# A change to a kernel

A Trainium2 kernel in raw Bass. Each change is traced through the code before it is run; then its result is given, and at the end why.

## The inputs

From the reference program:

~~~python
D_MODEL = 1024
BATCH = 1
SEQ = 256
DEPTH = 2
D_MIX = D_MODEL
MLA_HEADS = 8
NOPE_DIM = 64
ROPE_DIM = 32
V_DIM = 64
QK_DIM = NOPE_DIM + ROPE_DIM
Q_RANK = 256
KV_RANK = 128
MLA_WIDTH = MLA_HEADS * V_DIM
LRU_WIDTH = D_MIX - MLA_WIDTH
LRU_BLOCKS = 8
LRU_BLOCK = LRU_WIDTH // LRU_BLOCKS
CONV_WIDTH = 4
LRU_C = 8.0
IN_SPLITS = (Q_RANK, Q_RANK + KV_RANK, Q_RANK + KV_RANK + ROPE_DIM,
             Q_RANK + KV_RANK + ROPE_DIM + LRU_WIDTH)
IN_COLS = Q_RANK + KV_RANK + ROPE_DIM + 2 * LRU_WIDTH
D_FF = 2816
N_EXPERTS = 8
TOP_K = 2
D_FF_EXPERT = 3584
N_DENSE = (DEPTH + 1) // 2
N_MOE = DEPTH // 2
ROPE_THETA = 10000.0
Q_BLOCK = 128
EPS = 1e-6
kernel_name = "hymba_mla_rglru_moe_adaln_trunk"
~~~

The reference program's inputs, by name, type and shape:

~~~text
x: float32 [1, 256, 1024]
c: float32 [1, 1024]
positions: int32 [1, 256]
w_ada: float32 [2, 2, 1024, 3072]
b_ada: float32 [2, 2, 3072]
norm_gain: float32 [2, 2, 1024]
w_in: float32 [2, 1024, 1440]
latent_gain: float32 [2, 384]
w_q_up: float32 [2, 256, 768]
w_kv_up: float32 [2, 128, 1024]
q_gain: float32 [2, 96]
k_gain: float32 [2, 96]
conv_w: float32 [2, 4, 512]
conv_b: float32 [2, 512]
w_a: float32 [2, 8, 64, 64]
b_a: float32 [2, 512]
w_x: float32 [2, 8, 64, 64]
b_x: float32 [2, 512]
lru_lambda: float32 [2, 512]
out_gain: float32 [2, 1024]
w_out: float32 [2, 1024, 1024]
ffn_w_gate: float32 [1, 1024, 2816]
ffn_w_up: float32 [1, 1024, 2816]
ffn_w_down: float32 [1, 2816, 1024]
router_w: float32 [1, 1024, 8]
moe_w_gate: float32 [1, 8, 1024, 3584]
moe_w_up: float32 [1, 8, 1024, 3584]
moe_w_down: float32 [1, 8, 3584, 1024]
~~~

## The kernel

This version passes the check below. Parts that the changes do not touch are left out, as marked.

~~~python
from contextlib import ExitStack
import numpy as np
import concourse.bass as bass
from concourse import mybir
from concourse.alu_op_type import AluOpType as ALU
F32 = mybir.dt.float32
F32R = mybir.dt.float32r
I32 = mybir.dt.int32
U32 = mybir.dt.uint32
ACT = mybir.ActivationFunctionType
AX = mybir.AxisListType.X
P = 128
# ... lines 13 to 17 left out
EFT = 4
SLOTS = 7
SPLITS = 3
# ... lines 21 to 25 left out
def trunk(nc, x_in, c_in, pos_in, w_ada, b_ada, norm_gain, w_in, latent_gain, w_q_up, w_kv_up, q_gain, k_gain,
          conv_w, conv_b, w_a, b_a, w_x, b_x, lru_lambda, out_gain, w_out, ffn_gate, ffn_up, ffn_down,
          router_w, moe_gate, moe_up, moe_down, out):
    _, SEQ, D = x_in.shape
    DEPTH = w_ada.shape[0]
    IN_COLS = w_in.shape[2]
# ... lines 32 to 43 left out
    NE = router_w.shape[2]
    D_FFE = moe_gate.shape[3]
    LAT = Q_RANK + KV_RANK + ROPE
    NT = SEQ // P
    KD = D // P
# ... lines 49 to 57 left out
    with ExitStack() as ctx:
        def sb(name, cols, dt=F32):
            return ctx.enter_context(nc.sbuf_tensor(name, [P, cols], dt))
# ... lines 61 to 65 left out
        def sem(name):
            if name not in sems:
                sems[name] = ctx.enter_context(nc.semaphore(name))
            return sems[name]
        ps = ctx.enter_context(nc.psum_tensor("ps", [P, 8, 512], F32))
        PIECE = KD * EW
        HALFP = PIECE // 2
        arena = sb("arena", SLOTS * PIECE)
# ... lines 74 to 79 left out
        F, Fr = two_views("F", 3724)
        ident = sb("ident", P)
# ... lines 82 to 84 left out
        ones = sb("ones", P)
        zero = sb("zero", 2)
        iota = sb("iota", SEQ + 1)
        colA = sb("colA", 126)
        colB = sb("colB", 96)
        adav = sb("adav", 4 * 24)[:, :].rearrange("p (a n) -> p a n", a=4)
        adaA = sb("adaA", 4 * KD)[:, :].rearrange("p (a n) -> p a n", a=4)
        cact = sb("cact", KD)
        hb = sb("hb", 16)
        m2ls = sb("m2ls", 2 * LT)
        st = sb("st", 48)
        rs = sb("rs", 48)
        mx = sb("mx", 2 * H)
        den = sb("den", 2 * H)
        mark = sb("mark", 16)
        posm = sb("posm", NT * NE)[:, :].rearrange("p (t e) -> p t e", t=NT)
# ... lines 101 to 106 stand in the diff
        wl = splitr[:, SPLITS * HALFP:].rearrange("p (s n) -> p s n", s=SPLITS)
        tokens, tokensr = two_views("tokens", 3 * D)
        def part(buf, at, *dims):
            n = int(np.prod(dims))
            v = buf[:, at:at + n]
            if len(dims) == 1:
                return v
            names = "abcd"[:len(dims)]
            return v.rearrange(f"p ({' '.join(names)}) -> p {' '.join(names)}",
                               **{k: d for k, d in zip(names[1:], dims[1:])})
        xn = part(F, 0, NT, D)
        gr = part(F, 0, LT, SEQ)
        cT = part(F, 1024, 3, SEQ)
        xp = part(F, 1792, LT, SEQ + TAPS - 1)
        maskr = part(Fr, 2828, P)
        mask = part(F, 2956, P)
# ... lines 123 to 140 left out
        cn = part(work, 12800, NT, LAT)
# ... lines 142 to 154 left out
        f_tg = part(F, 0, FT * SEQ)
        f_hid = part(F, FT * SEQ, FT * SEQ)
        hh = part(tokensr, 0, KD, SEQ)
        hl = hTr
        fh = part(tokensr, KD * SEQ, 2, FT * SEQ)
        fl = part(Fr, 2 * FT * SEQ, 2, FT * SEQ)
        hTh = part(tokensr, 0, KD, P)
        hTl = part(tokensr, KD * P, KD, P)
        fTs = part(tokensr, 2 * KD * P, 2, EFT * P)
        hnat = part(F, 0, NT, D)
        e_tg = part(F, 2048, EW)
        e_hid = part(F, 2560, EW)
        fTs_last = part(Fr, 2048, 2, EFT * P)
# ... lines 168 to 175 stand in the diff
        rowbuf = part(work, 12800, 512)
        cpad = part(work, 17728, KD, 63)
        pick = part(work, 18232, 8)
        gacc = lq.rearrange("p i n -> p (i n)")
        ynat = hT[:, 0:KD // 2, :].rearrange("p k n -> p (k n)")
        moe_gate_acc = part(tokens, 2 * D, D)
        moe_gate_bias = tokens[0:1, 0:D]
        gate_row = hT[:, KD // 2:KD, :].rearrange("p k n -> p (k n)")
        pos_i = sb("pos_i", NT, I32)
        pos_f = sb("pos_f", NT)
# ... lines 186 to 189 left out
        SPLIT0, TOKENS = CELLS, CELLS + 2 * SPLITS * HALFP // CELL
        def place(cell, cols):
            if cell < CELLS:
                return arena[:, cell * CELL:cell * CELL + cols]
            if cell < TOKENS:
                return split[:, (cell - SPLIT0) * CELL:(cell - SPLIT0) * CELL + cols]
            return tokens[:, 0:cols]
# ... lines 197 to 215 left out
        GATE = (((0, 1, 1, 2 * D), (1, 1, 2, 2 * D), (2, 1, TOKENS, 2 * D), (3, 1, 5, 2 * D), (4, 1, 6, 2 * D),
# ... lines 217 to 256 left out
        NP = len(pieces)
        HP = 2 * NP
# ... lines 259 to 263 left out
        for kind, a, i, cell, _ in fills:
# ... lines 265 to 267 left out
        for kind, a, i, cell, _ in late:
# ... lines 269 to 271 left out
        def fill_sem(cell):
            return sem("small_in" if cell is None else f"place{cell}_in")
        def late_sem(cell):
            return sem(f"late{cell}_in")
        def wait_fill(eng, kind, a, i):
            cell, value = landed[kind, a, i]
            eng.wait_ge(late_sem(cell) if (kind, a) == ("ada", 2) else fill_sem(cell), value)
            return cell
# ... lines 280 to 307 left out
        def bank2(b, n=2):
            return ps[:, b:b + n, :].rearrange("p b n -> p (b n)")
# ... lines 310 to 319 left out
        def _(sp):
# ... lines 321 to 333 left out
            for n, (kind, a, i, cell, waits) in enumerate(fills):
# ... lines 335 to 349 left out
                if kind == "ada":
                    w = ada_cols(a)
                    sp.dma_start(place(cell, w), w_ada[a // 2, a % 2, i * P:(i + 1) * P, 0:w]).then_inc(s, 16)
# ... lines 353 to 375 left out
            def rest(p, e, n0, n1):
                for i in range(n0, n1):
                    n = i + (pieces[min(i + 1, NP - 1)] == ("d", 0))
                    if pieces[i] != ("d", 0):
                        sp.wait_ge(sem("w_lo"), p * HP + 2 * (n - SLOTS) + 2)
# ... lines 381 to 395 left out
        def _(pool):
            g = nc.gpsimd
            g.memset(ident[:, :], 0.0).then_inc(sem("g0"), 1)
# ... lines 399 to 415 left out
            for l in range(DEPTH):
# ... lines 417 to 423 left out
                g.memset(wbd[:, 0, :, :], 0.0).then_inc(sem("pad"), 1)
                g.memset(wbd[:, 1, :, :], 0.0).then_inc(sem("pad"), 1)
                g.memset(xp[:, :, 0:TAPS - 1], 0.0).then_inc(sem("pad"), 1)
# ... lines 427 to 432 stand in the diff
                        if kind == "gate":
                            dst, src = gate_piece(a, k)
                            g.dma_start(dst, src).then_inc(sem("late_gate_in"), 16)
                            continue
                        if kind == "bias":
                            g.dma_start(ffn_gate_bias, b_ada[0, 1, 2 * D:].unsqueeze(0))\
                                .then_inc(sem("late_bias_in"), 16)
                            continue
                        g.dma_start(place(cell, 3 * D), w_ada[a // 2, a % 2, k * P:(k + 1) * P, :])\
                            .then_inc(late_sem(cell), 16)
# ... lines 443 to 453 stand in the diff
            pool.wait_ge(sem("meta"), 1)
# ... lines 455 to 464 stand in the diff
            tr = nc.tensor.transpose
            def ada_rows(k):
                w = place(wait_fill(pe, "ada", 0, k), 2 * D)
                for r in range(4):
                    last = mm(ps[32 * r:32 * r + 32, 7, :], cpad[:, k, 31 - r:63 - r], w[:, 512 * r:512 * r + 512],
                              start=k == 0, stop=k == KD - 1, skip_group_check=True)
                last.then_inc(sem("ada_row"), 1)
            def row_columns(rows, bank):
                for i in range(4):
                    last = mm(ps[:, bank, 8 * i:8 * i + 8], rows[:, i * P:(i + 1) * P], pick, start=True, stop=True)
                return last
            def ada_columns(acc, js, bank, last_step):
                pe.wait_ge(sem("ada_step"), last_step)
                for j in js:
                    last = mm(ps[:, bank, j:j + 96], acc[:, j * P:(j + 1) * P], ones[:, 0:96],
                              start=True, stop=True)
                return last
            def ada_reduce(acc, n, bank, last_step):
                ada_columns(acc, range(n), bank, last_step).then_inc(sem("ada_red"), 1)
            def norm_transposes():
                for t in range(NT):
                    pe.wait_ge(sem("xn"), t + 1)
                    for j in range(KD):
                        last = tr(ps[:, j // 2, (j % 2) * SEQ + t * P:(j % 2) * SEQ + (t + 1) * P],
                                  xn[:, t, j * P:(j + 1) * P], ident[:, :])
                last.then_inc(sem("xT_ps"), 1)
            def gate_row_sums(acc, bank):
                for half in range(2):
                    last = mm(ps[:, bank + half, :], ones[:, :], acc[:, 512 * half:512 * half + 512], start=True, stop=True)
                last.then_inc(sem("grow_ps"), 1)
            def tile_transposes(n, t):
                pe.wait_ge(sem("xn"), 2 * n + t + 1)
                for j in range(KD):
# ... lines 498 to 503 stand in the diff
            def mixer(l):
                if l == 0:
                    pe.wait_ge(sem("cpad"), 2)
                    for k in range(4):
                        ada_rows(k)
                if l == 0:
# ... lines 510 to 517 stand in the diff
                    tile_transposes(2, 0)
# ... lines 519 to 526 stand in the diff
                def latents(t, k):
                    return mm(ps[:, 4 + t, 0:LAT], hT[:, k, t * P:(t + 1) * P], win(k, 0, LAT),
                              start=(k == 0), stop=(k == KD - 1), skip_group_check=True)
                def recurrent(which, k):
                    b0 = (6, 0)[which]
                    for i in range(LT):
                        c0 = LAT + which * LRU + i * P
                        last = mm(ps[:, b0 + i // 2, (i % 2) * SEQ:(i % 2 + 1) * SEQ], win(k, c0, c0 + P),
# ... lines 535 to 548 stand in the diff
                        last = recurrent(0, k)
                    if i == 3:
                        last.then_inc(sem("rec_ps"), 1)
                        pe.wait_ge(sem("cn"), 2 * l + 2)
                        if l == 0:
                            pe.wait_ge(sem("gate_ok"), 1)
                        for c in range(3):
                            for t in range(NT):
                                last = tr(ps[:, 2 + c // 2, (c % 2) * SEQ + t * P:(c % 2) * SEQ + (t + 1) * P],
                                          cn[:, t, c * P:(c + 1) * P], ident[:, :])
# ... lines 559 to 602 left out
                for half in range(2):
                    mm(ps[:, 4 + half, :].rearrange("p (h n) -> p h n", h=4), identr[:, :], four, start=True, stop=False,
                       skip_group_check=True)
# ... lines 606 to 615 left out
                for b in range(4):
                    bank = (6, 7, 0, 1)[b]
# ... lines 618 to 624 left out
                pe.wait_ge(sem("xr"), l + 1)
# ... lines 626 to 662 left out
                parts = [part(place(wait_fill(pe, "wout", l, i), 3 * D), 0, 3, D) for i in range(3)]
# ... lines 664 to 675 left out
                for t in range(NT):
                    for i in range(LT):
                        last = mm(ps[:, 3, t:t + 1], la[:, i, t * P:(t + 1) * P], ones[:, 0:1],
# ... lines 679 to 685 left out
                        project(t, half, LT, 2 * t + half)
            def dense():
                tile_transposes(1, 0)
# ... lines 689 to 694 stand in the diff
                    mm(out_, h, xl, start=False, stop=False, skip_group_check=True)
                    return mm(out_, lo, xh, start=False, stop=last_, skip_group_check=True)
                def down_triple(out_, xh, xl, at, first, last_):
                    b, c0 = at
                    h, lo = wh[:, b, c0:c0 + 512], wl[:, b, c0:c0 + 512]
                    mm(out_, xh, h, start=first, stop=False, skip_group_check=True)
                    mm(out_, xh, lo, start=False, stop=False, skip_group_check=True)
                    return mm(out_, xl, h, start=False, stop=last_, skip_group_check=True)
                for n, (kind, c) in enumerate(units):
                    if n == len(units) - 1:
# ... lines 705 to 707 left out
                        ada_reduce(place(0, 3 * D), 2 * KD, 0, step["ada", 2, KD - 1])
                    pe.wait_ge(sem("f_lo"), n + 1)
                    if kind == "d":
                        pe.wait_ge(sem("fl"), c + 1)
                        for t in range(NT):
                            for half in range(2):
# ... lines 714 to 718 left out
                                if c == CHUNKS - 1 and (t, half) != (NT - 1, 1):
                                    last.then_inc(sem("down_ps"), 1)
# ... lines 721 to 724 left out
                    for f in range(FT):
                        for k in range(KD):
                            if n == 0 and f == 0 and k % 4 == 0:
                                pe.wait_ge(sem("hl"), NT + k // 4 + 1)
                            last = triple(ps[:, 2 * (c % 2) + (kind == "u"), f * SEQ:(f + 1) * SEQ],
                                          (n % SPLITS, k * FW + f * P), hh[:, k, :], hl[:, k, :], k == 0, k == KD - 1)
                    last.then_inc(sem("f_wused"), 1)
            def experts():
                def logits(t):
                    for k in range(KD):
                        last = mm(ps[:, 2 + t, 0:NE], hT[:, k, t * P:(t + 1) * P], rw[:, k, :],
                                  start=(k == 0), stop=(k == KD - 1))
                    last.then_inc(sem("lg_ps"), 1)
                tile_transposes(3, 0)
                for i in range(SPLITS):
# ... lines 740 to 746 stand in the diff
                    tile_ready(3, t)
                    logits(t)
                for t in range(NT):
                    for j in range(KD):
                        last = tr(ps[:, 4 + 2 * t + j // 4, (j % 4) * P:(j % 4 + 1) * P], hT[:, j, t * P:(t + 1) * P],
                                  ident[:, :])
                    last.then_inc(sem("hnat_ps"), 1)
                pe.wait_ge(sem("chosen"), 1)
                both = rs[:, 0:NT * NE]
                first = rs[:, 0:NE].unsqueeze(1).broadcast_to([P, 2, NE])
                mm(ps[:, 2, 0:2 * NE], tri, both, start=True, stop=False, skip_group_check=True)
                mm(ps[:, 2, NE:3 * NE].rearrange("p (a e) -> p a e", a=2), ones[:, :], first, start=False, stop=False,
                   skip_group_check=True)
                mm(ps[:, 2, 2 * NE:3 * NE], ones[:, :], rs[:, NE:2 * NE], start=False, stop=True, skip_group_check=True)\
# ... lines 761 to 765 left out
                pe.wait_ge(sem("gate_row"), 2)
# ... lines 767 to 778 left out
            def slot_rows(p):
                pe.wait_ge(sem("sel"), p + 1)
                for t in range(NT):
                    last = mm(ps[:, 7, 0:1], sel[:, t, :], w_row[:, t, 1:2], start=(t == 0), stop=(t == NT - 1))
                last.then_inc(sem("row_ps"), 1)
            def turn_rows(p):
                pe.wait_ge(sem("hrow"), 16 * p)
                for k in range(KD):
                    last = tr(ps[:, 2 + k // 4, (k % 4) * P:(k % 4 + 1) * P], hrow[:, k * P:(k + 1) * P], ident[:, :])
                    if k % 4 == 3:
                        last.then_inc(sem("gath_ps"), 1)
            def weights(p):
                for t in range(NT):
                    tr(ps[:, 7, t * P:(t + 1) * P], sel[:, t, :], ident[:, :])
                for t in range(NT):
# ... lines 794 to 810 stand in the diff
                    for half in range(2):
                        mm(ps[:, 2 - 2 * t + half, :], swT[:, t * P:(t + 1) * P],
                           ynat[:, half * 512:(half + 1) * 512], start=True, stop=True)\
                            .then_inc(sem("last_ps"), 1)
            def one_pass(p):
                def triple(out_, xh, xl, at, n, first, last_):
                    b, c0 = at
                    h, lo = wh[:, b, c0:c0 + n], wl[:, b, c0:c0 + n]
                    mm(out_, xh, h, start=first, stop=False, skip_group_check=True)
                    mm(out_, xh, lo, start=False, stop=False, skip_group_check=True)
                    return mm(out_, xl, h, start=False, stop=last_, skip_group_check=True)
                for j in range(HP):
                    kind, c = pieces[j // 2]
# ... lines 824 to 851 stand in the diff
                        turn_rows(p + 1)
                    if j in turn_after:
                        c = turn_after[j]
                        pe.wait_ge(sem("e_hid"), p * ECHUNKS + c + 1)
                        if c == 1:
                            pe.wait_ge(sem("swT"), p + 1)
                        if c == 5:
                            pe.wait_ge(sem("slot_row"), p + 1)
                        for f in range(EFT):
                            last = tr(ps[:, 6 + c % 2, f * P:(f + 1) * P], e_hid[:, f * P:(f + 1) * P], ident[:, :])
# ... lines 862 to 866 left out
            tr(ps[:, 0, 0:126], rowsA[0:126, :], ident[0:126, 0:126])
            tr(ps[0:QK, 0, 224:228], rowsC[0:4, :], ident[0:4, 0:4])
            tr(ps[:, 0, P:P + 96], rowsB[0:96, :], ident[0:96, 0:96]).then_inc(sem("cols_ps"), 1)
# ... lines 870 to 877 left out
        def _(act):
# ... lines 879 to 916 left out
            A(identr[:, :], ident[:, :], ACT.Copy).then_inc(sem("a_set"), 1)
            A(maskr, mask, ACT.Copy).then_inc(sem("a_set"), 1)
# ... lines 919 to 931 left out
            def norm(n):
# ... lines 933 to 938 left out
                A(rowbuf, ps[:, 7, :], ACT.Copy).then_inc(sem("row_sb"), 1)
# ... lines 940 to 945 left out
            def mixer(l):
                norm(2 * l)
                for t in range(NT):
                    act.wait_ge(sem("cn"), 2 * l + t + 1)
# ... lines 950 to 956 left out
                A(xp[:, :, TAPS - 1:], bank2(6).rearrange("p (i n) -> p i n", i=LT), ACT.Copy).then_inc(sem("xp"), 1)
# ... lines 958 to 963 left out
                A(gr, bank2(0).rearrange("p (i n) -> p i n", i=LT), ACT.Copy).then_inc(sem("rec_sb"), 1)
# ... lines 965 to 979 left out
                def turned_q(t, bq):
                    act.wait_ge(sem("qkT_ps"), 4 * l + 2 * t + 1)
                    A(qT[0:QK, :, t * P:(t + 1) * P], ps[0:QK, bq:bq + 2, :].rearrange("p b (h n) -> p (b h) n", h=4),
                      ACT.Copy, scale=gainc[0:QK, 4 + l:5 + l]).then_inc(sem("qT"), 1)
# ... lines 984 to 998 left out
                def exps(n, buf, b0, keys, at, heads):
                    act.wait_ge(sem("nmax"), 3 * l + n + 1)
                    per = 512 // keys
# ... lines 1002 to 1011 left out
                A(PT[:, 1, 4:8, :].rearrange("p h n -> p (h n)"), ps[:, 0, :], ACT.Copy).then_inc(sem("pT_a"), 1)
# ... lines 1013 to 1043 left out
                if l == 0:
                    act.wait_ge(sem("ffn_g0_in"), 16)
                    act.wait_ge(sem("wout_done"), 4)
                    A(wh[:, 0, :], unit("g", 0), ACT.Copy).then_inc(sem("f_hi"), 1)
                else:
                    act.wait_ge(sem("piece0_in"), 16)
                    act.wait_ge(sem("wout_done"), 12)
                    A(wh[:, 0, :], piece_half(0), ACT.Copy).then_inc(sem("w_hi"), 1)
            def dense():
                def high(n):
                    kind, c = units[n]
                    act.wait_ge(sem(f"ffn_{kind}{c % 3}_in"), 16 * (c // 3 + 1))
                    if n >= SPLITS:
# ... lines 1057 to 1062 stand in the diff
                        act.wait_ge(sem(ready), tile_count(1, t))
                        A(hh[:, 4 * half:4 * half + 4, t * P:(t + 1) * P], hT[:, 4 * half:4 * half + 4, t * P:(t + 1) * P],
                          ACT.Copy).then_inc(sem("hh"), 1)
                high(1)
                high(2)
                for n, (kind, c) in enumerate(units):
                    if kind == "u":
# ... lines 1070 to 1072 left out
                        A(fh[:, c % 2, :], f_hid, ACT.Copy).then_inc(sem("fh"), 1)
                    if n + SPLITS < len(units):
                        high(n + SPLITS)
                act.wait_ge(sem("grow_ps"), 2)
                A(gacc, bank2(2), ACT.Copy).then_inc(sem("gate_row"), 1)
            def experts():
                norm(3)
                high(0, 1)
                for t in range(NT):
                    act.wait_ge(sem("hnat_ps"), t + 1)
                    A(hnat[:, t, :], bank2(4 + 2 * t), ACT.Copy).then_inc(sem("hnat"), 1)
                act.wait_ge(sem("grow_ps"), 4)
                A(gate_row, bank2(0), ACT.Copy).then_inc(sem("gate_row"), 1)
# ... lines 1086 to 1090 left out
                passes = act.value_load(meta[0:1, COUNT:COUNT + 1], min_val=NE, max_val=2 * NE)
                with act.Fori(0, passes) as p:
                    one_pass(p)
            def high(p, j):
# ... lines 1095 to 1097 left out
                act.wait_ge(sem("w_used"), p * HP + j + 1)
                A(wh[:, j % SPLITS, :], piece_half(j), ACT.Copy).then_inc(sem("w_hi"), 1)
            def high_h(p):
                for half in range(2):
                    act.wait_ge(sem("gath_ps"), 2 * p + half + 1)
                    A(hTh[:, half * 4:half * 4 + 4, :].rearrange("p k n -> p (k n)"), ps[:, 2 + half, :], ACT.Copy)\
# ... lines 1104 to 1114 stand in the diff
                    if j in silu_after:
                        c = silu_after[j]
                        act.wait_ge(sem("w_used"), p * HP + j + 1 + SPLITS)
                        A(e_tg, ps[:, 2 * (c % 2), :], ACT.Tanh, scale=0.5).then_inc(sem("e_tanh"), 1)
                    if j in turn_after:
                        act.wait_ge(sem("fT_ps"), p * ECHUNKS + turn_after[j] + 1)
                        A(fT_parts(turn_after[j])[0], ps[:, 6 + turn_after[j] % 2, :], ACT.Copy)\
# ... lines 1122 to 1124 left out
                    high(p, j + SPLITS)
# ... lines 1126 to 1132 left out
        def _(dve):
            v = nc.vector
            chain = [0]
            def link(ins):
                chain[0] += 1
                ins.then_inc(sem("dve"), 1)
                dve.wait_ge(sem("dve"), chain[0])
            roots = [0]
            def steps(kind, a, ks):
                for k in ks:
                    n = step[kind, a, k]
                    if kind == "ada":
                        w = place(wait_fill(dve, "ada", a, k), ada_cols(a))
                        acc = place((0, TOKENS, 0, TOKENS)[a], ada_cols(a))
                    else:
# ... lines 1148 to 1151 left out
                        k0, _, cell, at = [g for g in GATE[a] if g[0] <= k][-1]
# ... lines 1153 to 1243 left out
            def gate_broadcast(a, bank):
                dve.wait_ge(sem("grow_ps"), a + 1)
                dve.wait_ge(sem("bias_in"), 16 * (a // 2 + 1))
                v.tensor_tensor(gate_home(a), bank2(bank), gate_home(a), ALU.add).then_inc(sem("gate_ok"), 1)
# ... lines 1248 to 1267 left out
            def down_update(t, half):
                if (t, half) == (NT - 1, 1):
                    dve.wait_ge(sem("f_wused"), len(units))
                else:
                    dve.wait_ge(sem("down_ps"), 2 * t + half + 1)
                cols = slice(512 * half, 512 * half + 512)
# ... lines 1274 to 1279 left out
            def bc(col, n):
                return col.unsqueeze(2).broadcast_to([P, col.shape[1], n])
# ... lines 1282 to 1296 left out
            def mixer(l):
# ... lines 1298 to 1309 left out
                for t in range(NT):
                    dve.wait_ge(sem("lat_ps"), 2 * l + t + 1)
                    v.tensor_copy(cn[:, t, :], ps[:, 4 + t, 0:LAT]).then_inc(sem("cn"), 1)
                dve.wait_ge(sem("cn"), 2 * l + 2)
# ... lines 1314 to 1333 left out
                def taps(ws):
                    for w in ws:
# ... lines 1336 to 1341 left out
                        else:
                            last.then_inc(sem("xr"), 1)
# ... lines 1344 to 1391 left out
                v.tensor_copy(PT[:, 0, :, :].rearrange("p h n -> p (h n)"), bank2(4)).then_inc(sem("pT_d"), 1)
# ... lines 1393 to 1402 left out
                def heads_out(t):
                    dve.wait_ge(sem("o_ps"), 2 * l + t + 1)
                    v.tensor_tensor(osb[:, t, :, :], ps[:, 6 + t, :].rearrange("p (h n) -> p h n", h=H),
                                    bc(den[:, (1 - t) * H:(2 - t) * H], V), ALU.mult).then_inc(sem("o_sb"), 1)
# ... lines 1407 to 1432 left out
                def update(t, half, n, scale):
                    bank = (4 + 2 * t + half, 2 * t + half)[n]
                    cols = slice(512 * half, 512 * half + 512)
# ... lines 1436 to 1471 left out
            def dense():
                def low(n):
                    dve.wait_ge(sem("f_hi"), n + 1)
                    v.tensor_tensor(wl[:, n % SPLITS, :], unit(*units[n]), wh[:, n % SPLITS, :].bitcast(F32),
                                    ALU.subtract).then_inc(sem("f_lo"), 1)
# ... lines 1477 to 1514 left out
                dve.wait_ge(sem("gate_row"), 1)
# ... lines 1516 to 1521 left out
            def experts():
# ... lines 1523 to 1526 left out
                one = part(F, 2600, NT, 2, 8)
# ... lines 1528 to 1547 left out
                per = part(F, 2724, NE)
                inc = part(F, 2716, NE)
# ... lines 1550 to 1556 left out
                started = part(F, 2732, TABLE, NE)
                starts = part(F, 2872, TABLE, NE)
                pass_of = iota[:, 0:TABLE].unsqueeze(2).broadcast_to([P, TABLE, NE])
                ends = inc.unsqueeze(1).broadcast_to([P, TABLE, NE])
                link(v.tensor_tensor(started, ends, pass_of, ALU.is_le))
                link(v.tensor_tensor(starts, started, ends, ALU.mult))
                expert_of = part(F, 3012, TABLE)
                first_of = part(F, 3032, TABLE)
                link(v.tensor_reduce(expert_of, started, AX, ALU.add))
                link(v.tensor_reduce(first_of, starts, AX, ALU.max))
                link(v.tensor_scalar(expert_of, expert_of, float(NE - 1), None, ALU.min))
                link(v.tensor_tensor(first_of, iota[:, 0:TABLE], first_of, ALU.subtract))
                link(v.tensor_scalar(first_of, first_of, 1.0, None, ALU.min))
                link(v.tensor_copy(meta[:, 0:TABLE], expert_of))
                link(v.tensor_copy(meta[:, TABLE:COUNT], first_of))
# ... lines 1572 to 1589 stand in the diff
                        v.tensor_tensor(x[:, t, cols], x[:, t, cols], ps[:, 2 - 2 * t + half, :], ALU.add)\
                            .then_inc(sem("x_final"), 1)
            def low(p, j):
# ... lines 1593 to 1605 stand in the diff
                slots = iota[:, bass.ds(second * P + 1, P)]
# ... lines 1607 to 1622 stand in the diff
                    if j in silu_after:
                        c = silu_after[j]
                        dve.wait_ge(sem("e_tanh"), p * ECHUNKS + c + 1)
# ... lines 1626 to 1631 left out
                    if j in turn_after:
                        c = turn_after[j]
                        dve.wait_ge(sem("fT_hi"), p * ECHUNKS + c + 1)
                        high, low_ = fT_parts(c)
                        v.tensor_tensor(low_, ps[:, 6 + c % 2, :], high.bitcast(F32), ALU.subtract)\
# ... lines 1637 to 1650 stand in the diff
                if l == 0:
                    dense()
                else:
# ... lines 1654 to 1657 left out
def kernel(**inputs):
# ... lines 1659 to 1662 left out
    for name in _INS:
        a = np.ascontiguousarray(inputs[name])
        arrays[f"in_{name}"] = a
        args.append(nc.dram_tensor(f"in_{name}", a.shape, mybir.dt.from_np(a.dtype), kind="ExternalInput").ap())
    shape = arrays["in_x"].shape
    args.append(nc.dram_tensor("out_x", shape, F32, kind="ExternalOutput").ap())
# ... lines 1669 to 1671 left out
~~~

## The check

Each version is built for the chip and then run in the instruction-level simulator with its race detector on. The run must end, and the outputs must be finite and agree with the reference within bounds. A version can fail by a data race, a semaphore race, a deadlock, NaN or inf, wrong values, a read of memory that it has not written, or a refusal by the build. The simulator fills memory that was never written with NaN and refuses most reads of bytes that still belong to an earlier tile.

## Change 1, to the kernel above

~~~diff
--- before.py
+++ after.py
@@ -101,6 +101,8 @@
         wts = sb("wts", NT * NE)[:, :].rearrange("p (t e) -> p t e", t=NT)
         meta = sb("meta", 2 * (2 * NE + 1) + 1, I32)
         slot_row = sb("slot_row", 1, U32)
+        out_row = sb("out_row", 2 * NT, U32)
+        y_rows = nc.dram_tensor("y_rows", (2 * NE, P, D), F32, kind="Internal").ap()
         h_rows = nc.dram_tensor("h_rows", (SEQ, D), F32, kind="Internal").ap()
         split, splitr = two_views("split", 2 * SPLITS * HALFP)
         wh = splitr[:, 0:SPLITS * HALFP].rearrange("p (s n) -> p s n", s=SPLITS)
@@ -168,8 +170,7 @@
         sel = part(F, 3072, NT, P)
         swTr = part(Fr, 3328, NT * P)
         swT = swTr.bitcast(F32)
-        yh = part(tokensr, 2 * KD * P, D)
-        yl = part(Fr, 2048, D)
+        blank = part(tokens, 2 * D, D)
         w_row = rs[:, 32:36].rearrange("p (t c) -> p t c", t=NT)
         w_slot = rs[:, 36:37]
         hrow = part(F, 0, D)
@@ -427,6 +428,11 @@
                 pool.wait_ge(sem("pad"), 3 * (l + 1))
                 g.memset(mark[:, 0:1], 0.0).then_inc(sem("wbd_zero"), 1)
                 if l == 0:
+                    pool.wait_ge(sem("xr"), 1)
+                    g.memset(blank, 0.0).then_inc(sem("blank"), 1)
+                    pool.wait_ge(sem("blank"), 1)
+                    g.dma_start(y_rows[NE:].rearrange("o p d -> p o d"),
+                                blank.unsqueeze(1).broadcast_to([P, NE, D])).then_inc(sem("y_out"), 16)
                     for kind, a, k, cell, waits in late:
                         for name, value in waits:
                             pool.wait_ge(sem(name), value)
@@ -443,11 +449,10 @@
             pool.wait_ge(sem("ada_red"), 4)
             g.dma_start(moe_gate_bias, b_ada[1, 1, 2 * D:].unsqueeze(0)).then_inc(sem("late_bias_in"), 16)
             pool.wait_ge(sem("hnat_ps"), 2)
-            g.memset(swT, 0.0).then_inc(sem("no_outputs"), 1)
             g.memset(ynat, 0.0).then_inc(sem("no_outputs"), 1)
             g.iota(w_row[:, :, 1:2], pattern=[[P, NT], [1, 1]], base=0, channel_multiplier=1,
                    allow_small_or_imprecise_dtypes=True).then_inc(sem("no_outputs"), 1)
-            pool.wait_ge(sem("no_outputs"), 3)
+            pool.wait_ge(sem("no_outputs"), 2)
             g.memset(mark[:, 3:4], 0.0).then_inc(sem("y_sb"), 1)
             pool.wait_ge(sem("hnat"), 2)
             g.dma_start(h_rows.rearrange("(t p) d -> p t d", p=P), hnat).then_inc(sem("late_bias_in"), 16)
@@ -455,10 +460,21 @@
             pool.wait_ge(sem("late_bias_in"), 48)
             passes = pool.value_load(meta[0:1, COUNT:COUNT + 1], min_val=NE, max_val=2 * NE)
             with pool.Fori(0, passes) as p:
+                pool.wait_ge(sem("y_sb"), p + 1)
+                g.dma_start(y_rows[bass.ds(p, 1)].rearrange("o p d -> p (o d)"), ynat).then_inc(sem("y_out"), 16)
                 pool.wait_ge(sem("slot_row"), p + 1)
                 pool.value_load(meta[0:1, bass.ds(p, 1)], min_val=0, max_val=NE - 1)
                 g.indirect_dma_start(hrow, None, h_rows, bass.IndirectOffsetOnAxis(ap=slot_row[:, 0:1], axis=0))\
                     .then_inc(sem("hrow"), 16)
+            flat = y_rows.rearrange("o p d -> (o p) d")
+            pool.wait_ge(sem("out_row"), 1)
+            for r in range(2):
+                for t in range(NT):
+                    if r:
+                        pool.wait_ge(sem("x_add"), 16 * NT)
+                    g.indirect_dma_start(x[:, t, :], None, flat,
+                                         bass.IndirectOffsetOnAxis(ap=out_row[:, 2 * t + r:2 * t + r + 1], axis=0),
+                                         compute_op=ALU.add).then_inc(sem("x_add"), 16)
         @block.tensor
         def _(pe):
             mm = nc.tensor.matmul
@@ -498,6 +514,11 @@
                     last = tr(ps[:, tile_bank(n, t) + j // 4, (j % 4) * P:(j % 4 + 1) * P], xn[:, t, j * P:(j + 1) * P],
                               ident[:, :])
                 last.then_inc(sem("xT_ps"), 1)
+            def idle_products(bank, n):
+                wide = ident[:, :].unsqueeze(1).broadcast_to([P, 4, P])
+                for _ in range(n):
+                    mm(ps[:, bank, :].rearrange("p (h n) -> p h n", h=4), ident[:, :], wide, start=True, stop=True,
+                       skip_group_check=True)
             def tile_ready(n, t):
                 pe.wait_ge(sem("hT_act"), tile_count(n, t))
                 pe.wait_ge(sem("hT_dve"), tile_count(n, t))
@@ -510,8 +531,11 @@
                     norm_transposes()
                     for k in range(4, KD):
                         ada_rows(k)
+                        if k == KD - 2:
+                            idle_products(5, 1)
                     pe.wait_ge(sem("row_sb"), 1)
                     row_columns(rowbuf, 6).then_inc(sem("ada_red"), 1)
+                    idle_products(5, 2)
                     pe.wait_ge(sem("hT_act"), 1)
                     pe.wait_ge(sem("hT_dve"), 1)
                 else:
@@ -519,8 +543,7 @@
                     pe.wait_ge(sem("x_new"), 2 * NT)
                     gate_row_sums(place(0, CELL)[:, 2 * D:], 6)
                     tile_transposes(2, 1)
-                    for t in range(NT):
-                        tile_ready(2, t)
+                    tile_ready(2, 0)
                 parts = []
                 def win(k, a, b):
                     return parts[k // 2][:, k % 2, a:b]
@@ -535,14 +558,21 @@
                                   hT[:, k, :], start=(k == 0 and i % 2 == 0), stop=(k == KD - 1),
                                   skip_group_check=True)
                     return last
+                if l == 1:
+                    for i in range(4):
+                        parts.append(part(place(wait_fill(pe, "win", l, i), 2 * IN_COLS), 0, 2, IN_COLS))
+                    for k in range(KD):
+                        latents(0, k)
+                    tile_ready(2, 1)
                 for i in range(4):
-                    parts.append(part(place(wait_fill(pe, "win", l, i), 2 * IN_COLS), 0, 2, IN_COLS))
+                    if l == 0:
+                        parts.append(part(place(wait_fill(pe, "win", l, i), 2 * IN_COLS), 0, 2, IN_COLS))
                     pair = (2 * i, 2 * i + 1)
-                    for t in range(NT):
+                    for t in range(l, NT):
                         for k in pair:
                             last = latents(t, k)
                         if i == 3:
-                            last.then_inc(sem("lat_ps"), 1)
+                            last.then_inc(sem("lat_ps"), l + 1)
                     if l == 1 and i == 0:
                         pe.wait_ge(sem("gate_ok"), 3)
                     for k in pair:
@@ -689,6 +719,7 @@
                 pe.wait_ge(sem("x_new"), 1)
                 ada_reduce(place(TOKENS, 3 * D), 2 * KD, 0, step["ada", 1, KD - 1])
                 tile_transposes(1, 1)
+                idle_products(2, 5)
                 def triple(out_, w, xh, xl, first, last_):
                     h, lo = (s[:, w[0], w[1]:w[1] + P] for s in (wh, wl))
                     mm(out_, h, xh, start=first, stop=False, skip_group_check=True)
@@ -740,7 +771,9 @@
                     mm(ps[:, 0, 0:1], ident[:, :], zero[:, 0:1], start=True, stop=True).then_inc(sem("w_used"), 1)
                 pe.wait_ge(sem("gate_ok"), 4)
                 gate_row_sums(moe_gate_acc, 0)
+                idle_products(2, 1)
                 tile_transposes(3, 1)
+                idle_products(2, 1)
                 pe.wait_ge(sem("consts"), 4)
                 pe.wait_ge(sem("rw_in"), 16)
                 for t in range(NT):
@@ -794,17 +827,8 @@
                     last = mm(ps[:, 7, NT * P:NT * P + 1], sel[:, t, :], w_row[:, t, 0:1], start=(t == 0),
                               stop=(t == NT - 1))
                 last.then_inc(sem("swT_ps"), 1)
-            def spread(p):
-                pe.wait_ge(sem("yl"), p + 1)
-                pe.wait_ge(sem("hT_lo"), 2 * p + 2)
-                for t in range(NT):
-                    rows = swTr[:, t * P:(t + 1) * P]
-                    for half in range(2):
-                        cols = slice(half * 512, (half + 1) * 512)
-                        mm(ps[:, 2 + 2 * t + half, :], rows, yh[:, cols], start=True, stop=False)
-                        last = mm(ps[:, 2 + 2 * t + half, :], rows, yl[:, cols], start=False, stop=True)
-                    last.then_inc(sem("spread_ps"), 1)
             def last_spread(p):
+                idle_products(6, 2)
                 pe.wait_ge(sem("y_sb"), p + 1)
                 pe.wait_ge(sem("hT_lo"), 2 * p + 2)
                 for t in range(NT):
@@ -824,28 +848,28 @@
                     half = j % 2
                     if kind == "g" and c == 0:
                         pe.wait_ge(sem("hT_lo"), 2 * p + half + 1)
-                    if kind == "g" and c == 1 and half == 0:
-                        pe.wait_ge(sem("x_add"), 2 * p + 1)
                     if kind == "d" and half == 0:
                         if c == 0:
-                            pe.wait_ge(sem("x_add"), 2 * p + 2)
+                            pe.wait_ge(sem("y_sb"), p + 1)
                         pe.wait_ge(sem("fT_lo"), p * ECHUNKS + c + 1)
                     pe.wait_ge(sem("w_lo"), p * HP + j + 1)
                     if kind == "d":
-                        for f in range(EFT // 2):
-                            ff = half * EFT // 2 + f
-                            for n in range(2):
+                        order = [(f, n) for f in range(EFT // 2) for n in range(2)]
+                        if j == HP - 1:
+                            order = [(f, n) for n in range(2) for f in range(EFT // 2)]
+                        for f, n in order:
+                                ff = half * EFT // 2 + f
                                 last = triple(ps[:, 4 + n, :], *(x_[:, ff * P:(ff + 1) * P] for x_ in fT_parts(c)),
                                               (j % SPLITS, f * D + n * 512), 512, c == 0 and ff == 0,
                                               c == ECHUNKS - 1 and ff == EFT - 1)
+                                if j == HP - 1 and (f, n) == (EFT // 2 - 1, 0):
+                                    last.then_inc(sem("down_ps"), 1)
                     else:
                         for k in range(KD // 2):
                             kk = half * KD // 2 + k
                             last = triple(ps[:, 2 * (c % 2) + (kind == "u"), :], hTh[:, kk, :], hTl[:, kk, :],
                                           (j % SPLITS, k * EW), EW, kk == 0, kk == KD - 1)
                     last.then_inc(sem("w_used"), 1)
-                    if j == 2:
-                        spread(p)
                     if j == ROWS_AFTER:
                         slot_rows(p + 1)
                     if j == GATHER_AFTER:
@@ -1057,6 +1081,7 @@
                         act.wait_ge(sem("f_wused"), n - SPLITS + 1)
                     A(wh[:, n % SPLITS, :], unit(kind, c), ACT.Copy).then_inc(sem("f_hi"), 1)
                 sum_squares(1)
+                act.wait_ge(sem("y_out"), 16)
                 for t in range(NT):
                     evacuate_tile(1, t)
                     for half, ready in enumerate(("hT_act", "hT_dve")):
@@ -1104,11 +1129,7 @@
                         .then_inc(sem("hT_hi"), 1)
             def one_pass(p):
                 for j in range(HP):
-                    if j == 0:
-                        act.wait_ge(sem("y_sb"), p + 1)
-                        A(yh, ynat, ACT.Copy).then_inc(sem("yh"), 1)
                     if j == 3:
-                        act.wait_ge(sem("spread_ps"), 2 * p + 2)
                         act.wait_ge(sem("swT_ps"), p + 1)
                         A(swTr, ps[:, 7, 0:NT * P], ACT.Copy)
                         A(w_slot, ps[:, 7, NT * P:NT * P + 1], ACT.Copy).then_inc(sem("swT"), 1)
@@ -1572,18 +1593,39 @@
                 dve.wait_ge(sem("w_exp"), 1)
                 link(v.tensor_scalar(st[:, 10:12], st[:, 8:10], 0.5, 0.5, ALU.mult, ALU.add))
                 link(v.tensor_scalar(st[:, 8:10], st[:, 8:10], -0.5, 0.5, ALU.mult, ALU.add))
+                shares = part(F, 2732, NT, 2, NE)
                 for r, w in ((0, st[:, 8:10]), (1, st[:, 10:12])):
-                    last = v.tensor_tensor(one[:, :, r, :], one[:, :, r, :], bc(w, NE), ALU.mult)
+                    last = v.tensor_tensor(shares[:, :, r, :], one[:, :, r, :], bc(w, NE), ALU.mult)
                 link(last)
-                link(v.tensor_tensor(wts, one[:, :, 0, :], one[:, :, 1, :], ALU.add))
+                link(v.tensor_tensor(wts, shares[:, :, 0, :], shares[:, :, 1, :], ALU.add))
                 v.tensor_copy(w_row[:, :, 0:1], wts[:, :, 0:1]).then_inc(sem("meta"), 1)
-                low_h(0)
+                first_slot = part(F, 2764, NE)
+                slot_of = part(F, 2772, NT, NE)
+                of_both = part(F, 2788, NT, 2, NE)
+                slot = part(F, 2820, NT, 2)
+                kept = part(F, 2824, NT, 2)
+                most = part(F, 2828, 1)
+                link(v.tensor_tensor(first_slot, inc, per, ALU.subtract))
+                link(v.scalar_tensor_tensor(out=slot_of, in0=first_slot.unsqueeze(1).broadcast_to([P, NT, NE]),
+                                            scalar=float(P), in1=posm, op0=ALU.mult, op1=ALU.add))
+                for r in range(2):
+                    last = v.tensor_tensor(of_both[:, :, r, :], one[:, :, r, :], slot_of, ALU.mult)
+                link(last)
+                low_half(0, 0)
+                link(v.tensor_reduce(slot.rearrange("p t r -> p (t r)"), of_both.rearrange("p t r e -> p (t r) e"), AX,
+                                     ALU.add))
+                link(v.tensor_scalar(most, inc[:, NE - 1:NE], float(P), -float(P), ALU.mult, ALU.add))
+                link(v.tensor_scalar(kept, slot, most, None, ALU.is_le))
+                link(v.scalar_tensor_tensor(out=slot, in0=slot, scalar=float(P - 1), in1=kept, op0=ALU.add, op1=ALU.mult))
+                v.tensor_copy(out_row[:, :], slot.rearrange("p t r -> p (t r)")).then_inc(sem("out_row"), 1)
+                low_half(0, 1)
                 low(0, 1)
                 low(0, 2)
                 passes = dve.value_load(meta[0:1, COUNT:COUNT + 1], min_val=NE, max_val=2 * NE)
                 with dve.Fori(0, passes) as p:
                     one_pass(p)
                 for t in range(NT):
+                    dve.wait_ge(sem("x_add"), 16 * 2 * NT)
                     for half in range(2):
                         dve.wait_ge(sem("last_ps"), 2 * t + half + 1)
                         cols = slice(512 * half, 512 * half + 512)
@@ -1593,13 +1635,14 @@
                 dve.wait_ge(sem("w_hi"), p * HP + j + 1)
                 v.tensor_tensor(wl[:, j % SPLITS, :], piece_half(j), wh[:, j % SPLITS, :].bitcast(F32),
                                 ALU.subtract).then_inc(sem("w_lo"), 1)
+            def low_half(p, half):
+                dve.wait_ge(sem("hT_hi"), 2 * p + half + 1)
+                v.tensor_tensor(hTl[:, half * 4:half * 4 + 4, :].rearrange("p k n -> p (k n)"), ps[:, 2 + half, :],
+                                hTh[:, half * 4:half * 4 + 4, :].rearrange("p k n -> p (k n)").bitcast(F32),
+                                ALU.subtract).then_inc(sem("hT_lo"), 1)
             def low_h(p):
                 for half in range(2):
-                    dve.wait_ge(sem("hT_hi"), 2 * p + half + 1)
-                    v.tensor_tensor(hTl[:, half * 4:half * 4 + 4, :].rearrange("p k n -> p (k n)"),
-                                    ps[:, 2 + half, :],
-                                    hTh[:, half * 4:half * 4 + 4, :].rearrange("p k n -> p (k n)").bitcast(F32),
-                                    ALU.subtract).then_inc(sem("hT_lo"), 1)
+                    low_half(p, half)
             def select(p):
                 e = dve.value_load(meta[0:1, bass.ds(p, 1)], min_val=0, max_val=NE - 1)
                 second = dve.value_load(meta[0:1, bass.ds(p + TABLE, 1)], min_val=0, max_val=1)
@@ -1607,16 +1650,8 @@
                 for t in range(NT):
                     v.tensor_scalar(sel[:, t, :], slots, posm[:, t, bass.ds(e, 1)], None, ALU.is_equal)
                 v.tensor_copy(w_row[:, :, 0:1], wts[:, :, bass.ds(e, 1)]).then_inc(sem("sel"), 1)
-            def add(p, t):
-                dve.wait_ge(sem("spread_ps"), 2 * p + t + 1)
-                v.tensor_tensor(x[:, t, :], x[:, t, :], bank2(2 + 2 * t), ALU.add).then_inc(sem("x_add"), 1)
             def one_pass(p):
                 for j in range(HP):
-                    if j == 0:
-                        dve.wait_ge(sem("yh"), p + 1)
-                        v.tensor_tensor(yl, ynat, yh.bitcast(F32), ALU.subtract).then_inc(sem("yl"), 1)
-                    if j in (2, 3):
-                        add(p, j - 2)
                     if j == 10:
                         dve.wait_ge(sem("swT_ps"), p + 1)
                         select(p + 1)
@@ -1637,14 +1672,21 @@
                             .then_inc(sem("fT_lo"), 1)
                     if j == ROWS_AFTER + 2:
                         dve.wait_ge(sem("row_ps"), p + 1)
+                        dve.wait_ge(sem("y_out"), 16 * (p + 2))
                         v.tensor_copy(slot_row[:, 0:1], ps[:, 7, 0:1]).then_inc(sem("slot_row"), 1)
                     if j == SPLIT_H_AFTER:
                         low_h(p + 1)
                     if j == HP - 1:
-                        dve.wait_ge(sem("w_used"), (p + 1) * HP + SPLITS)
                         dve.wait_ge(sem("swT"), p + 1)
-                        v.scalar_tensor_tensor(out=ynat, in0=bank2(4), scalar=w_slot, in1=gate_row, op0=ALU.mult,
-                                               op1=ALU.mult).then_inc(sem("y_sb"), 1)
+                        for n in range(2):
+                            if n:
+                                dve.wait_ge(sem("w_used"), (p + 1) * HP + SPLITS)
+                            else:
+                                dve.wait_ge(sem("down_ps"), p + 2 * NT)
+                            cols = slice(512 * n, 512 * n + 512)
+                            last = v.scalar_tensor_tensor(out=ynat[:, cols], in0=ps[:, 4 + n, :], scalar=w_slot,
+                                                          in1=gate_row[:, cols], op0=ALU.mult, op1=ALU.mult)
+                        last.then_inc(sem("y_sb"), 1)
                     low(p, j + SPLITS)
             for l in range(DEPTH):
                 mixer(l)
~~~

### Trace

1. Hunks in order.
   - New `out_row` (4 U32 columns) and DRAM `y_rows` (16,128,1024).
   - `yh`/`yl` give way to `blank`, tokens 2048..3072.
   - Pool: layer 0 waits `xr`, zeroes `blank` and stores it to `y_rows[8:]`. The `swT` memset goes, and `no_outputs` 3 becomes 2. The loop stores `ynat` to `y_rows[p]`. Four accumulating gathers into `x` follow.
   - PE: `idle_products` on banks 5, 2, 6. Layer 1 `latents(0,k)` come ahead of `tile_ready(2,1)`, and `lat_ps` rises by `l + 1`. `spread` goes. `x_add` waits become a `y_sb` wait. The last piece is reordered with a `down_ps` increment.
   - ACT: a `y_out` wait in dense; the `yh` copy and `spread_ps` wait go.
   - DVE: `shares`, slot arithmetic, `low_half`, final `x_add` wait, `y_out` wait, `ynat` in halves.

2. Do the gather indices match the stores? The loop stores at trip p the `ynat` left by pass p-1, and trip 0 stores zeros. So pass q lands in block q+1. `slots = iota[:, ds(second * P + 1, P)]` makes positions 1-based. `slot_of` is 128·(inc-per)+pos, so pass q, lane s gives 128q+s+1, and adding `P - 1` gives 128(q+1)+s. That is the stored row. With second = 1, positions 129..256 move to the next block, also right.

3. What of the last pass? `most` is 128·(passes-1), and `kept` is `slot <= most`. A final-pass row has slot at least most+1, so it becomes index 0, a zero row of block 0. `last_spread` adds that pass. The largest kept index is 128·passes-1, at most 2047 of 2048 rows. Column `2 * t + r` agrees with the (t r) flattening.

4. Scratch in F: `shares` 2732..2764, `first_slot` ..2772, `slot_of` ..2788, `of_both` ..2820, `slot` ..2824, `kept` ..2828, `most` 2828. They cover `started` (2732..2868), dead once `expert_of` and `starts` are reduced. `inc` 2716..2724, `per` 2724..2732 and `one` 2600..2632 stay intact. `one` is no longer multiplied in place, so `of_both` sees pure one-hots. Each dependent step is behind `link`. The `low_half(0, 0)` between them keeps the `hT_lo` counts 1 and 2.

5. Is all of `y_rows` written before the gathers? Blocks 8..15 are zeroed early. At least 8 trips write 0..7. For trip p the DVE waits `y_out >= 16 * (p + 2)` before `slot_row`, and the Pool waits `slot_row >= p + 1`. At p=0 that is 32, at p=7 it is 144: the store has fully landed before the Pool goes on. No two stores share the semaphore in flight. The early zero store is seen by ACT's `y_out` wait of 16 in dense, long before the loop.

6. Is `ynat` overwritten under its store? The DVE writes it at `j == HP - 1`, after that same `y_out` wait in its own order. No cycle arises: the store needs `y_sb >= p + 1`, already given by the mark or by pass p-1.

7. Gathers: r=0 goes to x[:,0] and x[:,1], count 32. r=1 waits for 32 before adding to the same bytes. The Trainium skill's DMA page demands this completion wait for accumulates, and allows accumulate only from GpSimd, which issues here. DVE waits 64 before its last add. Duplicate source rows are harmless; each destination partition is named once.

8. Removed waits. `w_slot` is rewritten by ACT at j=3 of pass p while DVE of pass p-1 reads it at HP-1: is that still ordered? ACT at j=2 runs `high(p, 5)`, which waits `w_used` p·HP+6. With 3 initial counts that is piece 2 of pass p. PE's piece 2 waits `w_lo` p·HP+3, made by `low(p-1, HP+2)`, after the DVE product. Ordered.

9. Banks 4 and 5: the first down product of pass p waits `y_sb >= p + 1`, so the DVE reads are over. Banks 2 and 3 are guarded by `hT_lo` 2p+1 and 2p+2 before chunk 1.

10. `down_ps`: dense gives 3 increments (all but (1,1)). Pass p adds one, reaching p+4, and DVE waits `p + 2 * NT` = p+4. The increment sits on the last n=0 product; what remains writes bank 5 while DVE reads bank 4. n=1 waits for `w_used`. The accumulation flags follow ff, so n-outer order keeps start and stop right.

11. Layer 1 latents: eight `latents(0, k)` into bank 4 after `tile_ready(2, 0)`, then tile 1 alone. `lat_ps` goes from 2 to 4 on the last one; DVE waits 3 then 4, both met late enough. The tile 1 transposes may still be read then, in a bank given by `tile_bank(2, 1)`, whose body is left out. Gate sums hold 6 and 7, so banks 2 and 3 look likely, but no printed line says so. Whether all four `win` cells can load before any use rests on the omitted waits.

12. `blank`: tokens 2048..3072 also hold gate piece (2,1,TOKENS,2·D). PE waits `gate_ok` 1 in layer 0 before the `cn` transposes, and `xr` is later in the mixer; the exact DVE position is left out. The next known writer is `fh`, behind ACT's `y_out` wait. The `late` list's cells are not printed.

13. Idle products. Bank 5 in layer 0 precedes latents on the same engine. Bank 2 in dense follows `tile_transposes(1, 1)`, whose `xn` wait follows the tile 1 updates. Bank 6 in `last_spread` follows `fT_lo` of the last chunk. In `experts` the first `idle_products(2, 1)` comes before `tile_transposes(3, 1)`, while DVE's `update(1, 0, 1)` reads bank 2. Is that read over? PE holds `xn` 7 and `gate_ok` 4. The DVE line raising the latter is left out, so this is open. The second one, after `xn` 8, is ordered, and `logits(0)` uses bank 2 too.

14. `idle_products` operands: F32 `ident`, 4x128 columns, 512 fp32, one bank. Legal. The memset on Pool targets SBUF. `last_spread` uses `swT`, written by ACT in every pass, so the lost memset leaves no unwritten read.

15. Weighing: indices, counts and the replaced waits all close. The riskiest new access is the accumulating gather into `x`, closed by `pool.wait_ge(sem("x_add"), 16 * NT)` together with the `y_out` wait before `slot_row`. Among what stays open is a possible PSUM conflict on bank 2 in `experts`, or a race on `blank`, both depending on unprinted lines. No printed line shows a failure, so the forecast is a pass, with a data race as the next candidate.

Verdict before the run: it passes the check (chance of passing: 70 in 100).

### Result

The version passed the check. It also gave the right result on a Trainium2 chip.

## Why change 1 passed

A near version failed with a data race:

~~~text
RaceCondition: Single-core race (core 0)
WRITE(arena) without proper synchronization with prior op READ(arena) which is PE instruction #1738, but this WRITE is only synchronized with PE instructions through #1717.
Prior Instruction I-2427 :  PE Matmult out=[dt.float32@ps_set+3072:[[4096, 128], [1, 256]]] in=[dt.float32@hT_set+512:[[2048, 128], [1, 256]], dt.float32@arena_set+21920:[[28672, 128], [1, 128]]] start_tensor_calc=False stop_tensor_calc=False tile_size=(128, 128) tile_position=(0, 0) 
Current Instruction I-5016 : DVE TensorCopy wait:S[lat_ps]>=3 out=[dt.float32@arena_set+22016:[[28672, 128], [1, 416]]] in=[dt.float32@ps_set+2048:[[4096, 128], [1, 416]]]  update:S[cn]++1
~~~

From that version to this one:

~~~diff
--- before.py
+++ after.py
@@ -563,6 +563,5 @@
                         parts.append(part(place(wait_fill(pe, "win", l, i), 2 * IN_COLS), 0, 2, IN_COLS))
                     for k in range(KD):
-                        last = latents(0, k)
-                    last.then_inc(sem("lat_ps"), 1)
+                        latents(0, k)
                     tile_ready(2, 1)
                 for i in range(4):
@@ -574,5 +573,5 @@
                             last = latents(t, k)
                         if i == 3:
-                            last.then_inc(sem("lat_ps"), 1)
+                            last.then_inc(sem("lat_ps"), l + 1)
                     if l == 1 and i == 0:
                         pe.wait_ge(sem("gate_ok"), 3)
~~~

The fragile place is layer 1's split of the latents. `cn = part(work, 12800, NT, LAT)` lies in `arena`, and the message puts tile 0 of it at columns 22016 to 22432. The prior read takes columns 21920 to 22048, so 32 columns overlap. It writes ps+3072, which is bank 6, with hT+512. That fits `recurrent(0, 2)`, whose weights start 416 columns (`LAT`) into a `win` piece. So `cn` may be written only after those products.

This version keeps that order with `last.then_inc(sem("lat_ps"), l + 1)` under `if i == 3`. In layer 1 the count goes from 2 to 4 after the last tile 1 latent. `recurrent(0, 2)` was issued at i = 1, and the Trainium skill's TensorE page says matmuls complete in program order. DVE's wait for 3 therefore covers it.

The near version raised `lat_ps` to 3 right after the tile 0 latents, before `tile_ready(2, 1)`. The bank 4 data was complete, but the weights under `cn` were still wanted. The message shows this: wait `S[lat_ps]>=3`, ordered only through PE #1717, with the read at #1738. The rule comes from the message and the code: a semaphore that frees an aliased buffer must follow its last reader.

The trace in hindsight. The forecast was right. Recounts agree: gather index 128(q+1)+s, at most 2047; `y_out` 32 and 144; `w_used` p·HP+6; `down_ps` p+4; `x_add` 32 and 64.

The real risk got one phrase in step 11, "both met late enough". It gave no reason: `cn` aliasing the `win` weights was never checked, and step 15 ranked the gathers first instead.

Steps 11, 12 and 13 rested on left-out lines: `tile_bank`, the `late` cells and the line raising `gate_ok`. The pass settles for the checker bank 2 in `experts`, `blank`, and the loading of the `win` cells; the chip run shows a right result only.

To carry over. When products are reordered so that one tile finishes early, check what its completion semaphore frees besides the PSUM bank: where the consumer's output aliases the weights, the consumer must wait for an increment that follows the last product that reads them.
